# A change to a kernel

A Trainium2 kernel in raw Bass. Each change is traced through the code before it is run; then its result is given, and at the end why.

## The inputs

From the reference program:

~~~python
D_MODEL = 2048
BATCH = 1
SEQ = 256
DEPTH = 1
DEC_BATCH = 8
DEC_SEQ = 8
PAST_LEN = 1024
PAGE_SIZE = 128
HEAD_DIM = 64
ATT_HEADS = (D_MODEL // 2) // HEAD_DIM
ATT_GROUPS = ATT_HEADS // 4
ATT_HPG = ATT_HEADS // ATT_GROUPS
ATT_WIDTH = ATT_HEADS * HEAD_DIM
KV_WIDTH = ATT_GROUPS * HEAD_DIM
N_BRANCH = 3
CMP_BLOCK = 32
CMP_STRIDE = 16
CMP_RATIO = CMP_BLOCK // CMP_STRIDE
CMP_HIDDEN = 256
SEL_BLOCK = 64
N_SEL = 8
WINDOW = 512
Q_BLOCK = 128
HG_KEY = 128
HG_VAL = 128
HG_HEADS = (D_MODEL // 2) // HG_VAL
HG_WIDTH = HG_HEADS * HG_VAL
HG_CHUNK = 64
MIX_WIDTH = ATT_WIDTH + HG_WIDTH
D_FF = 256 * ((8 * D_MODEL // 3 + 255) // 256)
N_BUCKETS = 32
MAX_DISTANCE = 1024
EPS = 1e-6
IN_SPLITS = (ATT_WIDTH, 2 * N_BRANCH * KV_WIDTH, N_BRANCH * ATT_HEADS,
             HG_HEADS * HG_KEY, HG_HEADS * HG_KEY, HG_WIDTH, HG_WIDTH)
D_IN = sum(IN_SPLITS)
kernel_name = 'nsa_hgrn2_macaron_decode_step'
~~~

The reference program's inputs, by name, type and shape:

~~~text
x_prompt: float32 [1, 256, 2048]
x_sample: float32 [8, 8, 2048]
cache_cmp_kv: float32 [1, 80, 128, 2, 4, 64]
cache_slc_kv: float32 [1, 80, 128, 2, 4, 64]
state_win_kv: float32 [1, 8, 512, 2, 4, 64]
state_hgrn: float32 [1, 8, 8, 128, 128]
page_table: int32 [8, 8]
rel_bias_table: float32 [32, 16]
hgrn_lower_bound: float32 [2, 1024]
norm_ffn1: float32 [1, 2048]
w_ffn1_gate_up: float32 [1, 2048, 11264]
w_ffn1_down: float32 [1, 5632, 2048]
norm_mix: float32 [1, 2048]
w_in: float32 [1, 2048, 6704]
q_norm: float32 [1, 4, 4, 64]
k_norm: float32 [1, 3, 4, 64]
w_cmp1: float32 [1, 2, 2, 1024, 256]
b_cmp1: float32 [1, 2, 256]
w_cmp2: float32 [1, 2, 256, 64]
b_cmp2: float32 [1, 2, 64]
attn_out_norm: float32 [1, 1024]
hgrn_out_norm: float32 [1, 8, 128]
w_out: float32 [1, 2048, 2048]
norm_ffn2: float32 [1, 2048]
w_ffn2_gate_up: float32 [1, 2048, 11264]
w_ffn2_down: float32 [1, 5632, 2048]
~~~

## The kernel

This version passes the check below. Parts that the changes do not touch are left out, as marked.

~~~python
from contextlib import ExitStack
import numpy as np
import concourse.bass as bass
from concourse import mybir
F32 = mybir.dt.float32
F32R = mybir.dt.float32r
I32 = mybir.dt.int32
ALU = mybir.AluOpType
ACT = mybir.ActivationFunctionType
AX = mybir.AxisListType
P = 128
D = 2048
KT = D // P
TP, NB, TS = 256, 8, 8
T = TP + NB * TS
DFF = 5632
GROUPS = 2
# ... lines 18 to 20 left out
NPG = PAST // PAGE
HD, HEADS, G = 64, 16, 4
# ... lines 23 to 25 left out
HG = 8
# ... lines 27 to 31 left out
C_CP = C_CS + TS * 64
C_ALL = C_CP + TP * 16
NKS = 1616
# ... lines 35 to 40 stand in the diff
        self.make = make
    def __missing__(self, name):
        self[name] = self.make("s_" + name)
        return self[name]
class Chain:
    def __init__(self, eng, sem):
        self.eng, self.sem, self.base, self.k, self.mark = eng, sem, 0, 0, 0
    def __call__(self, ins):
        ins.then_inc(self.sem, 1)
        self.k += 1
        self.eng.wait_ge(self.sem, self.base + self.k)
# ... lines 52 to 57 left out
def build(nc, io, scr):
    ctx = ExitStack()
    with ctx:
        BASE = 16512
        KB = 1024
        def at(name, off, shape, dt=F32):
            n = 4
            for d in shape[1:]:
                n *= d
            assert off * KB + n <= 207.8 * KB, (name, off, n)
            return nc.alloc_sbuf_tensor_at(name, shape, dt, offset=BASE + -(-int(off * KB) // 32) * 32)
        s = Sems(lambda n: ctx.enter_context(nc.semaphore(n)))
        bank = [ctx.enter_context(nc.psum_tensor(f"bank{i}", [P, 512], F32)) for i in range(8)]
        ident = at("ident", 0, [P, P])
        ones = at("ones", 0.5, [P, P])
        pair_ones = at("pair_ones", 1, [P, P])
        same_gt = at("same_gt", 1.5, [P, P])
        gain1 = at("gain1", 2, [P, KT])
# ... lines 76 to 81 left out
        b1c = at("b1c", 2.3125, [P, 4])
        b2k = at("b2k", 2.34375, [P, 1])
        b2v = at("b2v", 2.375, [64, HD])
        eps_c = at("eps_c", 2.625, [P, 1])
# ... lines 86 to 89 left out
        table = at("table", 3.09375, [33, HEADS])
        ptab = at("ptab", 3.1875, [1, NB * NPG], I32)
# ... lines 92 to 94 left out
        kcs = at("kcs", 4.125, [P, 2, NB * 64])
        vcs = at("vcs", 8.125, [64, NB, G * HD])
        xt = at("xt", 16.125, [P, KT, T])
        xh = at("xh", 36.125, [P, KT, T], F32R)
        xl = at("xl", 56.125, [P, KT, T], F32R)
# ... lines 100 to 105 left out
        sq = at("sq", 195.2, [P, 4, T])
# ... lines 107 to 110 left out
        sqsum = at("sqsum", 202.95, [P, T])
        rt = at("rt", 204.25, [P, T])
        rs = at("rs", 206.5, [P, T])
# ... lines 114 to 120 left out
        xh2 = at("xh2", 140.125, [P, KT, T], F32R)
        xl2 = at("xl2", 160.125, [P, KT, T], F32R)
# ... lines 123 to 142 stand in the diff
        w1p = at("w1p", 90.125, [P, 2, 2, 8, 256])
        chp = at("chp", 122.125, [P, 8, 66])
# ... lines 145 to 187 left out
        am = at("am", 68.125, [P, HG, 64])
        ebl = at("ebl", 67.5, [P, HG, NB])
# ... lines 190 to 196 stand in the diff
        dn = lambda f, g: dict(kind="dn", f=f, g=g, n=2 * KT, body=8, size=HALF * P, m=P)
        phases = [ph(0, g) for g in range(GROUPS) for ph in (gu, dn)]
        phases += [dict(kind="in", t0=0, n=20, body=4, size=D, m=P, col=0),
# ... lines 200 to 204 left out
        for k, ph in enumerate(phases):
# ... lines 206 to 212 left out
        FFN1, MIX_IN, MIX_OUT, FFN2 = phases[:4], phases[4:7], phases[7:8], phases[8:]
        FFN1[-1]["norm"], MIX_OUT[0]["norm"] = 1, 2
        FIRST = dict(h=(hh, hl), sg=sg, ht=ht, tg=tg, tu=tu, rs=rs)
        SECOND = dict(h=(hh2, hl2), sg=sg2, ht=ht2, tg=tg2, tu=tu2, rs=rs2)
# ... lines 217 to 223 stand in the diff
            iters = ph["n"] // ph["body"]
            if ph["norm"]:
                for i in range(iters):
                    do(i, i == iters - 1)
                return
            if iters > 1:
                with eng.Fori(0, iters - 1) as i:
                    do(i, False)
            do(iters - 1, True)
# ... lines 233 to 245 left out
        def load_weights(sp, ph):
            def do(i, last):
                for j in range(ph["body"]):
                    a = ph["n0"] + j
                    sp.wait_ge(s["lo_ready"], a + 1 + ph["body"] * i)
                    dst = wraw[:, a % RAW, 0:ph["size"]].rearrange("p (k m) -> p k m", m=ph["m"])
                    sp.dma_start(dst, w_src(ph, i, j)).then_inc(s[f"raw{a % RAW}"], 16)
            steps(sp, ph, do)
        def split_hi(act, ph, a, i, size):
            act.wait_ge(s[f"raw{a % RAW}"], 16 * (a // RAW + 1) + 16 * (ph["body"] // RAW) * i)
            act.wait_ge(s["tile_done"], a + 1 + ph["body"] * i)
            act.activation(whi[:, a % 2, 0:size], wraw[:, a % RAW, 0:size], ACT.Copy).then_inc(s["hi_ready"], 1)
        def split_lo(dve, ph, a, i, size):
            dve.wait_ge(s["hi_ready"], a + 1 + ph["body"] * i)
            dve.tensor_tensor(wlo[:, a % 2, 0:size], wraw[:, a % RAW, 0:size], whi[:, a % 2, 0:size].bitcast(F32),
                              ALU.subtract).then_inc(s["lo_ready"], 1)
        def size_after(ph, j, last):
            return ph["next"] if last and j == ph["body"] - 1 else ph["size"]
        def act_phase(act, ph):
            def do(i, last):
                for j in range(ph["body"]):
                    a = ph["n0"] + j
                    if size := size_after(ph, j, last):
                        split_hi(act, ph, a + 1, i, size)
                    if ph["kind"] == "gu" and j % 2 == 0:
                        k = ph["pair0"] + j // 2
                        act.wait_ge(s["tg_ready"], k + 1 + 2 * i)
                        act.wait_ge(s["ev"], ph["ev0"] - 1 + j // 2 + 2 * i)
                        act.activation(ph["b"]["sg"][:, k % 2, :], ph["b"]["tg"][:, k % 2, :], ACT.Silu
                                       ).then_inc(s["sg_ready"], 1)
                    if ph["norm"] and (ph["kind"] == "out" or j % 2):
                        q = j if ph["kind"] == "out" else j // 2
# ... lines 278 to 284 stand in the diff
            def do(i, last):
                for j in range(ph["body"]):
# ... lines 287 to 334 left out
        def pe_phase(pe, ph):
            def do(i, last):
                for j in range(ph["body"]):
# ... lines 338 to 348 left out
                    for k in range(kts):
# ... lines 350 to 356 left out
                        mm = pe.matmul(b, wlo[:, a % 2, c], h[:, kk, :], start=False, stop=end)
                    mm.then_inc(s["tile_done"], 1)
            if ph["kind"] == "dn":
                pe.wait_ge(s["ev"], ph["ev0"])
            steps(pe, ph, do)
        def act_split_x(act, k, t):
            hi, lo = NORMS[k]["x"]
            act.activation(hi[:, t, :], xt[:, t, :], ACT.Copy, scale=NORMS[k]["gain"][:, t:t + 1]).then_inc(s["nxh"], 1)
        def dve_split_x(dve, k, t):
            hi, lo = NORMS[k]["x"]
            dve.wait_ge(s["nxh"], KT * k + t + 1)
# ... lines 368 to 410 stand in the diff
        TOK = [(0, P), (P, P), (2 * P, NB * TS)]
        def pe_compress_rows(pe, u, v, src, nch, ready, count):
# ... lines 413 to 427 stand in the diff
                    for j in range(8):
# ... lines 429 to 439 stand in the diff
            else:
                nb, cw = (2, 64) if nch == P else (1, 16)
                for g in range(G):
                    for b in range(nb):
                        o = (g * nb + b) * HD
                        for et in range(2):
                            c0 = g * nch + b * cw
# ... lines 447 to 478 stand in the diff
            for g2 in range(2):
                c = slice(g2 * nch, (g2 + 1) * nch)
                dve.scalar_tensor_tensor(out=dst(g2), in0=kq[0][:, c], scalar=gain_k[:, g2:g2 + 1], in1=kq[3][:, c],
                                         op0=ALU.mult, op1=ALU.mult).then_inc(s["c_kc"], 1)
        def dve_compress_values(dve, u, nch, i):
            dve.wait_ge(s["c_2"], u + 1)
            if nch == P:
                src = bank[7][0:64, :].rearrange("p (g b d) -> p b g d", g=4, b=2)
                for b in range(2):
                    dve.tensor_tensor(vcs[:, bass.ds(2 * i + b, 1), :].rearrange("p o (g d) -> p (o g) d", d=HD),
                                      src[:, b], b2v[:, :].unsqueeze(1).to_broadcast([64, 4, HD]),
                                      ALU.add).then_inc(s["c_vc"], 1)
            else:
# ... lines 492 to 507 stand in the diff
        def act_qk(act):
            act.activation(gsig[:, 0:TP], proj[0:48, T_GATE, 0:TP], ACT.Sigmoid).then_inc(s["g_sig"], 1)
# ... lines 510 to 512 left out
            for x in range(len(QK) + 1):
                if x < len(QK):
                    if x >= 2:
                        act.wait_ge(s["m_ss"], x - 1)
                    act.activation(msq[:, x % 2, :], proj[:, QK[x], :], ACT.Square).then_inc(s["m_sq"], 1)
                if x >= 1:
# ... lines 519 to 521 left out
                    act.activation(mrt[:, (x - 1) % 2, :], bank[(x - 1) % 2][:, 0:T], ACT.Sqrt, scale=1.0 / HD,
                                   bias=eps_c[:, 0:1]).then_inc(s["m_rt"], 1)
# ... lines 524 to 597 left out
        def mix_sync(sp):
# ... lines 599 to 622 left out
            for b in range(NB):
                sp.dma_start(io["o_win_sample"][0, b, 512 - TS:512].rearrange("t v g d -> t (v g d)"),
                             kvt[TS * b:TS * b + TS, 2, 1024:1536]).then_inc(s["kv_out"], 16)
            sp.wait_ge(s["g_sig"], 2)
            sp.dma_start(scr["gates"], gsig[:, TP:T]).then_inc(s["gs_out"], 16)
            sp.wait_ge(s["gs_out"], 16)
# ... lines 629 to 640 stand in the diff
                             ).then_inc(s["tb_ld"], 16)
            for h in range(HEADS):
                r = slice(TS * h, TS * h + TS)
                sp.dma_start(bbr[r, 0:1032], bias_ap(h * C_ALL + 120, [[1, TS], [1, 1032]])).then_inc(s["bb_ld"], 16)
                sp.dma_start(bbr[r, 1032:1552], bias_ap(h * C_ALL + C_WIN, [[1, TS], [1, 520]])).then_inc(s["bb_ld"], 16)
                sp.dma_start(bbr[r, 1552:1616], bias_ap(h * C_ALL + C_CS, [[64, TS], [1, 64]])).then_inc(s["bb_ld"], 16)
            sp.wait_ge(s["a_o"], 16)
            with sp.Fori(0, NB) as b:
                for k in range(NPG):
                    page = sp.value_load(ptab[0:1, bass.ds(NPG * b + k, 1)], min_val=0, max_val=cache_slc.shape[0] - 1)
# ... lines 651 to 655 left out
            sp.wait_ge(s["s_o"], 4 * NB + 1)
# ... lines 657 to 673 left out
        UNITS = [(i, g) for i in range(2) for g in range(G)]
# ... lines 675 to 884 left out
            def do(b, last):
                act.wait_ge(s["s_cm"], b + 1)
                exp(2, 1552, 1616).then_inc(s["s_ce"], 1)
                act.wait_ge(s["s_wm"], b + 1)
                exp(1, 1032, 1552).then_inc(s["s_e"], 1)
                if not last:
                    keys(b + 1)
                act.wait_ge(s["s_sm"], b + 1)
                exp(0, 0, 1032).then_inc(s["s_e"], 1)
                for r in (0, 2):
                    act.wait_ge(s["s_ptr"], 4 * b + r + 1)
                    act.activation(pts[:, r * 512:(r + 1) * 512], bank[r % 2][:, :], ACT.Copy).then_inc(s["s_eva"], 1)
# ... lines 897 to 993 left out
        CH, SUB = 64, 16
        NC = TP // CH
# ... lines 996 to 1353 left out
        def mix_dve(dve):
            link = Chain(dve, s["dve_chain"])
            dve.wait_ge(s["ev"], EV_IN)
# ... lines 1357 to 1364 left out
            dve.sem_inc(s["s_add"], 1)
            dve.sem_inc(s["s_o"], 1)
# ... lines 1367 to 1370 left out
        def mix_pool(pool):
            pool.wait_ge(s["ev"], EV_IN)
            pool.memset(q2[:, :, :, :, :].rearrange("p a b c t -> p (a b c t)"), 0.0).then_inc(s["q2_zero"], 1)
            pool.memset(chp[:, :, 64:66], 0.0).then_inc(s["chp_pad"], 1)
            pool_gates(pool)
# ... lines 1376 to 1432 stand in the diff
            for ph in MIX_OUT + FFN2:
                load_weights(sp, ph)
            mix_sync_end(sp)
# ... lines 1436 to 1441 stand in the diff
                (b2v[:, :], io["b_cmp2"][0, 1].unsqueeze(0).to_broadcast([64, HD])),
                (gain1[:, :], io["norm_ffn1"][0].rearrange("(k p) -> p k", p=P)),
# ... lines 1444 to 1447 left out
                (gain_att[:, :], io["attn_out_norm"][0].rearrange("(k p) -> p k", p=P)),
                (gain_hg[:, :], io["hgrn_out_norm"][0].rearrange("h d -> d h")),
# ... lines 1450 to 1491 stand in the diff
            for ph in MIX_IN:
                act_phase(act, ph)
            mix_act(act)
            split_hi(act, MIX_OUT[0], MIX_OUT[0]["n0"], 0, D)
            for ph in MIX_OUT:
                act_phase(act, ph)
# ... lines 1498 to 1546 stand in the diff
            dve_norm(dve, 1)
# ... lines 1548 to 1553 left out
            dve.wait_ge(s["ev"], FFN2[0]["ev0"])
# ... lines 1555 to 1606 stand in the diff
         ('o_hgrn_sample', (1, NB, HG, P, P))]
def _constants():
# ... lines 1609 to 1619 left out
    seen = np.concatenate([full >= 0, (win >= 0) & (win < 512),
                           np.tile(np.arange(64) < 63, TS), (cp >= 0) & np.tile(np.arange(16) < 15, TP)])
    onehot = np.zeros((33, C_ALL), np.float32)
    onehot[np.where(seen, bucket(dist), 32), np.arange(C_ALL)] = 1.0
# ... lines 1624 to 1630 left out
    cst, bst = 16 * np.arange(64)[:, None], 64 * np.arange(17)[None]
    ov = np.clip(np.minimum(cst + 32, bst + 64) - np.maximum(cst, bst), 0, None) / 32
# ... lines 1633 to 1644 stand in the diff
    for name, shape in _OUTS:
        io[name] = nc.dram_tensor(name, shape, F32, kind="ExternalOutput").ap()
    scr = {"bias": nc.dram_tensor("scratch_bias", (HEADS, C_ALL), F32, kind="Internal").ap(),
# ... lines 1648 to 1651 stand in the diff
~~~

## The check

Each version is built for the chip and then run in the instruction-level simulator with its race detector on. The run must end, and the outputs must be finite and agree with the reference within bounds. A version can fail by a data race, a semaphore race, a deadlock, NaN or inf, wrong values, a read of memory that it has not written, or a refusal by the build. The simulator fills memory that was never written with NaN and refuses most reads of bytes that still belong to an earlier tile.

## Change 1, to the kernel above

~~~diff
--- before.py
+++ after.py
@@ -35,6 +35,7 @@
 RAW = 4
 SLOTS = 5
 N_SMALL = 21
+NB_ROWS = -(-C_ALL // 512)
 class Sems(dict):
     def __init__(self, make):
         super().__init__()
@@ -123,20 +124,20 @@
         hl2 = at("hl2", 180.125, [P, FG, T], F32R)
         sq2 = at("sq2", 180.125, [P, 4, T])
         sqsum2 = at("sqsum2", 185.25, [P, T])
-        w1 = at("w1", 36.125, [P, 2, 2, 8, 256])
-        rows = at("rows", 68.125, [P, 2, 16, 256])
-        ch = [at(f"ch{v}", 100.125 + 16.25 * v, [P, 8, 520]) for v in range(2)]
-        rows_g = at("rows_g", 140.125, [P, 2, G, 16 * HD])
-        hc = at("hc", 132.75, [P, 2, 512])
-        w2 = at("w2", 136.75, [P, 2, 2, HD])
-        kraw = at("kraw", 189, [P, 256])
-        ksq = at("ksq", 190, [P, 256])
-        krt = at("krt", 191, [P, 256])
-        krs = at("krs", 201.2, [P, 256])
-        kq_s = [kraw, ksq, krt, krs]
-        xin = at("xin", 140.125, [P, 3, D])
+        brow = at("brow", 36.125, [HEADS, C_ALL])
+        w1raw = at("w1raw", 76.125, [P, 8, 2, 256])
+        pages = [at(f"pages{k}", 92.125 + 16 * k, [P, 16, G, 8, 8]) for k in range(2)]
+        sq0 = at("sq0", 124.125, [P, 4, T])
+        sqsum0 = at("sqsum0", 129.25, [P, T])
+        rt0 = at("rt0", 130.5, [P, T])
+        hc = at("hc", 132.125, [P, 2, 512])
+        kq_s = [at(f"kq_s{k}", 136.125 + k, [P, 256]) for k in range(4)]
+        w1h = at("w1h", 140.125, [P, 8, 2, 256], F32R)
+        w1l = at("w1l", 156.125, [P, 8, 2, 256], F32R)
+        chh = at("chh", 172.125, [P, 8, 520], F32R)
+        chl = at("chl", 188.375, [P, 8, 520], F32R)
+        w2 = at("w2", 204.75, [P, 2, 2, HD])
         onehot = at("onehot", 172.125, [33, C_ALL])
-        brow = at("brow", 197.125, [HEADS, 2, 512])
         q2 = at("q2", 36.125, [P, 2, 2, 4, T])
         kvt = at("kvt", 56.125, [P, 3, 12 * P])
         rows_p = at("rows_p", 74.125, [16, G, 16 * HD])
@@ -190,7 +191,6 @@
         ebc = at("ebc", 67.75, [P, 4, HG])
         vm_ = at("vm", 116.125, [64, 2, NB, P])
         s0 = at("s0", 36.125, [P, SLOTS, NB, P])
-        so = at("so", 76.125, [P, 3, D])
         block = ctx.enter_context(nc.Block())
         X = lambda a: a.rearrange("p a b -> p (a b)")
         gu = lambda f, g: dict(kind="gu", f=f, g=g, n=2 * FG, body=4, size=D, m=P)
@@ -217,7 +217,7 @@
         for ph in phases:
             ph["b"] = SECOND if ph.get("f") else FIRST
             ph["x"] = (xh2, xl2) if ph.get("f") else (xh, xl)
-        NORMS = [dict(x=(xh, xl), sq=sq, sum=sqsum, rt=rt, rs=rs, gain=gain1),
+        NORMS = [dict(x=(xh, xl), sq=sq0, sum=sqsum0, rt=rt0, rs=rs, gain=gain1),
                  dict(x=(xh, xl), sq=sq, sum=sqsum, rt=rt, rs=rs, gain=gain_mix),
                  dict(x=(xh2, xl2), sq=sq2, sum=sqsum2, rt=rt2, rs=rs2, gain=gain2)]
         def steps(eng, ph, do):
@@ -278,7 +278,7 @@
                         m = 4 * i + q
                         act.wait_ge(s["ev"], ph["ev0"] + m + 1)
                         act_split_x(act, ph["norm"], m)
-                        act.wait_ge(s["nsum"], KT * (ph["norm"] - 1) + m + 1)
+                        act.wait_ge(s["nsum"], KT * ph["norm"] + m + 1)
                         act.activation(NORMS[ph["norm"]]["sq"][:, q, :], xt[:, m, :], ACT.Square).then_inc(s["nsq"], 1)
             steps(act, ph, do)
         def dve_phase(dve, ph):
@@ -368,43 +368,25 @@
             dve.scalar_tensor_tensor(out=lo[:, t, :], in0=xt[:, t, :], scalar=NORMS[k]["gain"][:, t:t + 1],
                                      in1=hi[:, t, :].bitcast(F32), op0=ALU.mult, op1=ALU.subtract).then_inc(s["nxl"], 1)
         def act_norm(act, k):
-            if k == 0:
-                for t in range(KT):
-                    act_split_x(act, 0, t)
-                    if t >= 4:
-                        act.wait_ge(s["nss"], t - 3)
-                    act.activation(sq[:, t % 4, :], xt[:, t, :], ACT.Square).then_inc(s["nsq"], 1)
-            act.wait_ge(s["nss"], KT + k)
-            act.activation(NORMS[k]["rt"][:, :], bank[4][:, 0:T], ACT.Sqrt, scale=1.0 / D, bias=eps_c[:, 0:1]
+            act.wait_ge(s["nss"], k + 1)
+            act.activation(NORMS[k]["rt"][:, :], bank[7][:, 0:T], ACT.Sqrt, scale=1.0 / D, bias=eps_c[:, 0:1]
                            ).then_inc(s["nrt"], 1)
         def pe_norm(pe, k):
-            if k == 0:
-                for t in range(KT):
-                    pe.wait_ge(s["nsq"], t + 1)
-                    pe.matmul(bank[4][:, 0:T], ones[:, :], sq[:, t % 4, :], start=t == 0, stop=t == KT - 1
-                              ).then_inc(s["nss"], 1)
-            else:
-                pe.wait_ge(s["nsum"], KT * k + 4)
-                pe.matmul(bank[4][:, 0:T], ones[:, :], NORMS[k]["sum"][:, :], start=True, stop=True).then_inc(s["nss"], 1)
-            pe.wait_ge(s["nxl"], KT * (k + 1))
-        def pool_squares(pool, ph):
-            k = ph["norm"]
-            pool.wait_ge(s["ev"], ph["ev0"])
+            pe.wait_ge(s["nsum"], KT * (k + 1) + 4)
+            pe.matmul(bank[7][:, 0:T], ones[:, :], NORMS[k]["sum"][:, :], start=True, stop=True).then_inc(s["nss"], 1)
+        def pool_squares(pool, k):
+            if k:
+                pool.wait_ge(s["ev"], (FFN1[-1], MIX_OUT[0])[k - 1]["ev0"])
             if k == 2:
                 pool.wait_ge(s["x_mix"], KT)
             total, sq_ = NORMS[k]["sum"], NORMS[k]["sq"]
             pool.memset(total[:, :], 0.0).then_inc(s["sq_zero"], 1)
-            pool.wait_ge(s["sq_zero"], k)
-            def do(i, last):
-                for q in range(4):
-                    pool.wait_ge(s["nsq"], KT * k + q + 1 + 4 * i)
-                    pool.wait_ge(s["nsum"], KT * (k - 1) + 4 + q + 4 * i)
-                    pool.tensor_tensor(total[:, :], total[:, :], sq_[:, q, :], ALU.add).then_inc(s["nsum"], 1)
-            steps(pool, ph, do)
+            pool.wait_ge(s["sq_zero"], k + 1)
+            for t in range(KT):
+                pool.wait_ge(s["nsq"], KT * k + t + 1)
+                pool.wait_ge(s["nsum"], KT * k + 4 + t)
+                pool.tensor_tensor(total[:, :], total[:, :], sq_[:, t % 4, :], ALU.add).then_inc(s["nsum"], 1)
         def dve_norm(dve, k):
-            if k == 0:
-                for t in range(KT):
-                    dve_split_x(dve, 0, t)
             dve.wait_ge(s["nrt"], k + 1)
             dve.reciprocal(NORMS[k]["rs"][:, :], NORMS[k]["rt"][:, :]).then_inc(s["nrs"], 1)
             dve.wait_ge(s["nrs"], k + 1)
@@ -413,15 +395,14 @@
             pe.wait_ge(s[ready], count)
             for j in range(8):
                 b = bank[j % 4]
-                pe.wait_ge(s["c_ev" + "ad"[j % 2]], 4 * u + j // 2 + 1)
+                pe.wait_ge(s["c_ev" + "ad"[j % 2]], 4 * (u - 8) + j // 2 + 1)
                 for g in range(G):
-                    tr = pe.transpose(b[:, g * nch:(g + 1) * nch],
-                                      (src[0:nch, v, g] if nch == P else src[:, g])[:, j * P:(j + 1) * P], ident[0:nch, 0:nch])
+                    tr = pe.transpose(b[:, g * nch:(g + 1) * nch], src[:, g][:, j * P:(j + 1) * P], ident[0:nch, 0:nch])
                 tr.then_inc(s["c_tr"], 1)
         def pe_compress(pe, u, v, w1v, chv, hcv, w2v, nch):
             cols = 4 * nch
-            pe.wait_ge(s["c_eva"], 4 * u + 4 + 2)
-            pe.wait_ge(s["c_evd"], 4 * u + 4 + 2)
+            pe.wait_ge(s["c_eva"], 4 * (u - 8) + 4 + 2)
+            pe.wait_ge(s["c_evd"], 4 * (u - 8) + 4 + 2)
             for et in range(2):
                 pe.wait_ge(s["c_silu"], 2 * u + et + 1)
                 for r in range(2):
@@ -429,11 +410,13 @@
                         mm = pe.matmul(bank[4 + et][:, 0:cols], w1v[:, r, j, et * P:(et + 1) * P],
                                        chv[:, j, r:r + cols], start=(r, j) == (0, 0), stop=(r, j) == (1, 7))
                 mm.then_inc(s["c_h"], 1)
+            pe_compress_second(pe, u, v, hcv, w2v, nch)
+        def pe_compress_second(pe, u, v, hcv, w2v, nch):
             pe.wait_ge(s["c_silu"], 2 * u + 4)
             if v == 0:
                 for par in range(2):
                     for et in range(2):
-                        rhs = hcv[:, et, 0:cols].rearrange("p (g q c) -> p g q c", g=2, q=2)[:, :, par, :]
+                        rhs = hcv[:, et, 0:4 * nch].rearrange("p (g q c) -> p g q c", g=2, q=2)[:, :, par, :]
                         mm = pe.matmul(bank[6][64 * par:64 * par + 64, 0:2 * nch], w2v[:, 0, et, :], rhs,
                                        start=et == 0, stop=et == 1)
                 mm.then_inc(s["c_2"], 1)
@@ -447,32 +430,42 @@
                             mm = pe.matmul(bank[7][0:cw, o:o + HD], hcv[:, et, c0:c0 + cw], w2v[:, 1, et, :],
                                            start=et == 0, stop=et == 1)
                 mm.then_inc(s["c_2"], 1)
+        def key_sums(nch):
+            return bank[1][:, 0:256] if nch == P else bank[6][:, 256:256 + 2 * nch]
         def pe_compress_norm(pe, k, nch, kq):
             pe.wait_ge(s["c_sq"], k + 1)
-            pe.matmul(bank[6][:, 256:256 + 2 * nch], pair_ones[:, :], kq[1][:, 0:2 * nch], start=True, stop=True
+            pe.matmul(key_sums(nch), pair_ones[:, :], kq[1][:, 0:2 * nch], start=True, stop=True
                       ).then_inc(s["c_ss"], 1)
         def act_compress_rows(act, u, chv, nch):
             for j in range(0, 8, 2):
-                act.wait_ge(s["c_tr"], 8 * u + j + 17)
+                act.wait_ge(s["c_tr"], 8 * (u - 8) + j + 1)
                 act.activation(chv[:, j, 0:4 * nch], bank[j % 4][:, 0:4 * nch], ACT.Copy).then_inc(s["c_eva"], 1)
         def act_compress(act, u, v, hcv, nch):
             for et in range(2):
-                act.wait_ge(s["c_h"], 2 * u + et + 1)
+                act.wait_ge(s["c_h"], 2 * (u - 8) + et + 1)
                 act.activation(hcv[:, et, 0:4 * nch], bank[4 + et][:, 0:4 * nch], ACT.Silu,
                                bias=b1c[:, 2 * v + et:2 * v + et + 1]).then_inc(s["c_silu"], 1)
         def act_compress_norm(act, k, nch, kq):
+            act_compress_square(act, k, nch, kq)
+            act_compress_root(act, k, nch, kq)
+        def act_compress_square(act, k, nch, kq):
             act.wait_ge(s["c_kr"], k + 1)
             act.activation(kq[1][:, 0:2 * nch], kq[0][:, 0:2 * nch], ACT.Square).then_inc(s["c_sq"], 1)
+        def act_compress_root(act, k, nch, kq):
             act.wait_ge(s["c_ss"], k + 1)
-            act.activation(kq[2][:, 0:2 * nch], bank[6][:, 256:256 + 2 * nch], ACT.Sqrt, scale=1.0 / HD,
+            act.activation(kq[2][:, 0:2 * nch], key_sums(nch), ACT.Sqrt, scale=1.0 / HD,
                            bias=eps_c[:, 0:1]).then_inc(s["c_rt"], 1)
         def dve_compress(dve, u, v, chv, nch):
             for j in range(1, 8, 2):
-                dve.wait_ge(s["c_tr"], 8 * u + j + 17)
+                dve.wait_ge(s["c_tr"], 8 * (u - 8) + j + 1)
                 dve.tensor_copy(chv[:, j, 0:4 * nch], bank[j % 4][:, 0:4 * nch]).then_inc(s["c_evd"], 1)
         def dve_compress_keys(dve, u, k, nch, dst, kq):
+            dve_compress_bias(dve, u, nch, kq)
+            dve_compress_scale(dve, k, nch, dst, kq)
+        def dve_compress_bias(dve, u, nch, kq):
             dve.wait_ge(s["c_2"], u + 1)
             dve.tensor_scalar(kq[0][:, 0:2 * nch], bank[6][:, 0:2 * nch], b2k[:, 0:1], None, ALU.add).then_inc(s["c_kr"], 1)
+        def dve_compress_scale(dve, k, nch, dst, kq):
             dve.wait_ge(s["c_rt"], k + 1)
             dve.reciprocal(kq[3][:, 0:2 * nch], kq[2][:, 0:2 * nch]).then_inc(s["c_rs"], 1)
             dve.wait_ge(s["c_rs"], k + 1)
@@ -492,16 +485,136 @@
                 dve.tensor_tensor(vcp[:, :].rearrange("p (g d) -> p g d", d=HD),
                                   bank[7][0:16, 0:256].rearrange("p (g d) -> p g d", d=HD),
                                   b2v[0:16, :].unsqueeze(1).to_broadcast([16, 4, HD]), ALU.add).then_inc(s["c_vc"], 1)
-        def cached_units(eng, rows_of, rest):
-            rows_of(0, 0)
-            with eng.Fori(0, 3) as i:
-                for v in range(2):
-                    rows_of(2 * i + v + 1, 1 - v)
-                    rest(i, v)
-            rows_of(7, 1)
-            rest(3, 0)
-            rest(3, 1)
-        cache_cmp = io["cache_cmp_kv"][0].rearrange("n (c r) v g d -> n c r v (g d)", r=16)
+        UNITS_C = 8
+        def x_tiles(u):
+            return range(KT * (u - 1) // 6, KT * u // 6) if 1 <= u <= 6 else range(0)
+        def sync_cached(sp):
+            def unit(u):
+                v, i = u // 4, u % 4
+                for k in range(16):
+                    page = sp.value_load(ptab[0:1, 16 * i + k:16 * i + k + 1], min_val=0, max_val=cache_cmp.shape[0] - 1)
+                    if k == 0 and u >= 2:
+                        sp.wait_ge(s["c_lo"], 8 * (u - 1))
+                    sp.dma_start(pages[u % 2][:, k].rearrange("p g j c -> p (g j c)"),
+                                 cache_cmp[bass.ds(page, 1), v].rearrange("n p e -> (n p) e")
+                                 ).then_inc(s[f"rows_ld{u % 2}"], 16)
+            def first_layer(v, half):
+                return sp.dma_start(w1raw[:, 4 * half:4 * half + 4].rearrange("p j r e -> p (j r e)"),
+                                    io["w_first"][v, :, 2048 * half:2048 * half + 2048])
+            sp.dma_start(ident[:, :], io["c_ident"]).then_inc(s["ld_ident"], 16)
+            sp.dma_start(ptab[:, :], io["page_table"].rearrange("b n -> (b n)").unsqueeze(0)).then_inc(s["ld_pt"], 16)
+            first_layer(0, 0).then_inc(s["w1_ld0"], 16)
+            sp.wait_ge(s["ld_pt"], 16)
+            unit(0)
+            first_layer(0, 1).then_inc(s["w1_ld1"], 16)
+            sp.dma_start(xt[:, :, :], io["x_t"].rearrange("(k p) t -> p k t", p=P)).then_inc(s["ld_x"], 16)
+            for u in range(1, UNITS_C):
+                unit(u)
+                if u == 2:
+                    for half in range(2):
+                        sp.wait_ge(s["w1_lo"], 8)
+                        first_layer(1, half).then_inc(s[f"w1_ld{half}"], 16)
+        def act_first_layer(act, v, j):
+            act.wait_ge(s[f"w1_ld{j // 4}"], 16 * v + 16)
+            if v:
+                act.wait_ge(s["c_j"], 8 * 3 + j + 1)
+            act.activation(w1h[:, j], w1raw[:, j], ACT.Copy).then_inc(s["w1_hi"], 1)
+        def dve_first_layer(dve, v, j):
+            dve.wait_ge(s["w1_hi"], 8 * v + j + 1)
+            dve.tensor_tensor(w1l[:, j], w1raw[:, j], w1h[:, j].bitcast(F32), ALU.subtract
+                              ).then_inc(s["w1_lo"], 1)
+        def page_columns(u, j):
+            return pages[u % 2][:, :, :, j, :].rearrange("p n g c -> p g n c")
+        def chunk_columns(a, j):
+            return a[:, j, 0:512].rearrange("p (g n c) -> p g n c", g=G, n=16)
+        def act_cached(act):
+            for u in range(UNITS_C + 1):
+                for t in x_tiles(u):
+                    if t == 0:
+                        act.wait_ge(s["ld_x"], 16)
+                        act.wait_ge(s["b_out"], 16)
+                    act_split_x(act, 0, t)
+                    act.wait_ge(s["nsum"], t + 1)
+                    act.activation(sq0[:, t % 4, :], xt[:, t, :], ACT.Square).then_inc(s["nsq"], 1)
+                for j in range(8) if u < UNITS_C else ():
+                    if u % 4 == 0:
+                        act_first_layer(act, u // 4, j)
+                    if j == 0:
+                        act.wait_ge(s[f"rows_ld{u % 2}"], 256 * (u // 2) + 256)
+                    if u:
+                        act.wait_ge(s["c_j"], 8 * (u - 1) + j + 1)
+                    act.activation(chunk_columns(chh, j), page_columns(u, j), ACT.Copy).then_inc(s["c_hi"], 1)
+                if u == UNITS_C - 1:
+                    act_norm(act, 0)
+                    act.wait_ge(s["c_lo"], 8 * UNITS_C)
+                    split_hi(act, FFN1[0], 0, 0, D)
+                if u:
+                    act.wait_ge(s["c_j"], 8 * u)
+                    if u >= 2:
+                        act.wait_ge(s["c_2"], u - 1)
+                    for et in range(2):
+                        act.activation(hc[:, et, :], bank[cached_bank(u - 1) + et][:, :], ACT.Silu,
+                                       bias=b1c[:, 2 * ((u - 1) // 4) + et:2 * ((u - 1) // 4) + et + 1]
+                                       ).then_inc(s["c_silu"], 1)
+                if 2 <= u < 6:
+                    act_compress_square(act, u - 2, P, kq_s)
+                if 3 <= u < 7:
+                    act_compress_root(act, u - 3, P, kq_s)
+        def cached_bank(u):
+            return 4 - 2 * (u % 2)
+        def dve_cached(dve):
+            for u in range(UNITS_C + 2):
+                for t in x_tiles(u):
+                    dve_split_x(dve, 0, t)
+                for j in range(8) if u < UNITS_C else ():
+                    if u % 4 == 0:
+                        dve_first_layer(dve, u // 4, j)
+                    dve.wait_ge(s["c_hi"], 8 * u + j + 1)
+                    dve.tensor_tensor(chunk_columns(chl, j), page_columns(u, j), chunk_columns(chh, j).bitcast(F32),
+                                      ALU.subtract).then_inc(s["c_lo"], 1)
+                if u == UNITS_C - 1:
+                    dve_norm(dve, 0)
+                    split_lo(dve, FFN1[0], 0, 0, D)
+                if 2 <= u < 6:
+                    dve_compress_bias(dve, u - 2, P, kq_s)
+                elif u >= 6:
+                    dve_compress_values(dve, u - 2, P, u - 6)
+                if 3 <= u < 7:
+                    c = slice((u - 3) * P, (u - 2) * P)
+                    dve_compress_scale(dve, u - 3, P, lambda g2: kcs[:, g2, c], kq_s)
+        def pe_cached(pe):
+            for u in range(UNITS_C):
+                b0 = cached_bank(u)
+                if u >= 2:
+                    pe.wait_ge(s["c_silu"], 2 * u)
+                for j in range(8):
+                    if u % 4 == 0:
+                        pe.wait_ge(s["w1_lo"], 2 * u + j + 1)
+                    pe.wait_ge(s["c_lo"], 8 * u + j + 1)
+                    for r in range(2):
+                        for et in range(2):
+                            e = slice(et * P, (et + 1) * P)
+                            hi, lo = chh[:, j, r:r + 512], chl[:, j, r:r + 512]
+                            pe.matmul(bank[b0 + et][:, :], w1h[:, j, r, e], hi, start=(j, r) == (0, 0), stop=False)
+                            pe.matmul(bank[b0 + et][:, :], w1h[:, j, r, e], lo, start=False, stop=False)
+                            mm = pe.matmul(bank[b0 + et][:, :], w1l[:, j, r, e], hi, start=False, stop=(j, r) == (7, 1))
+                    mm.then_inc(s["c_j"], 1)
+                if u == UNITS_C - 1:
+                    pe_norm(pe, 0)
+                if u:
+                    pe_cached_second(pe, u - 1)
+                if 2 <= u < 6:
+                    if u > 2:
+                        pe.wait_ge(s["c_rt"], u - 2)
+                    pe_compress_norm(pe, u - 2, P, kq_s)
+            pe_cached_second(pe, UNITS_C - 1)
+        def pe_cached_second(pe, u):
+            if 0 < u < 4:
+                pe.wait_ge(s["c_kr"], u)
+            if u > 4:
+                pe.wait_ge(s["c_vc"], 2 * (u - 4))
+            pe_compress_second(pe, u, u // 4, hc, w2, P)
+        cache_cmp = io["cache_cmp"]
         cache_slc = io["cache_slc_kv"][0].rearrange("n t v g d -> n t v (g d)")
         QK = list(range(8)) + [T_SLC, T_SLC + 1, T_WIN, T_WIN + 1]
         EV_IN = MIX_IN[-1]["ev1"]
@@ -629,12 +742,12 @@
             for k, br in enumerate((1, 2, 0)):
                 sp.dma_start(gates_s[:, k, :], scr["gates"].rearrange("(r h) (t b) -> r (h t) b", r=3, b=NB)[br]
                              ).then_inc(s["gs_ld"], 16)
-            sp.wait_ge(s["c_tr"], 8 * 9 + 16)
+            sp.wait_ge(s["c_tr"], 8)
             for g in range(G):
                 sp.dma_start(rows_p[:, g, :].rearrange("c (r d) -> c r d", d=HD), prompt_rows[:, :, 1, g, :]
                              ).then_inc(s["rows_p"], 16)
             sp.wait_ge(s["c_vc"], 9)
-            sp.wait_ge(s["b_all"], 1)
+            sp.wait_ge(s["b_out"], 16)
             sp.dma_start(tb[:, :, :], bias_ap(0, [[1, P], [C_ALL, HEADS], [1, 256]])).then_inc(s["tb_ld"], 16)
             for i in range(2):
                 sp.dma_start(cpb[:, i, :, :], bias_ap(C_CP + i * P * 16, [[16, P], [C_ALL, HEADS], [1, 16]])
@@ -1376,57 +1489,16 @@
             pool_sample(pool)
             pool_hgrn(pool)
             pool_mixnorm(pool)
-        def out_group(idx):
-            return idx // 4, idx % 4
-        def pe_out(pe):
-            pe.wait_ge(s["ev"], phases[-1]["ev1"])
-            for idx in range(12):
-                i, q = out_group(idx)
-                t0, nt = TOK[i]
-                if idx >= 4:
-                    pe.wait_ge(s["y_ev" + "ad"[idx % 2]], idx // 2 - 1)
-                for k in range(4):
-                    tr = pe.transpose(bank[idx % 4][0:nt, k * P:(k + 1) * P], xt[:, 4 * q + k, t0:t0 + nt], ident[:, :])
-                tr.then_inc(s["y_tr"], 1)
-        def copy_out(eng, par, copy):
-            for idx in range(par, 12, 2):
-                i, q = out_group(idx)
-                nt = TOK[i][1]
-                eng.wait_ge(s["y_tr"], idx + 1)
-                copy(so[0:nt, i, q * 512:(q + 1) * 512], bank[idx % 4][0:nt, :]).then_inc(s["y_ev" + "ad"[par]], 1)
         def mix_sync_end(sp):
-            for i, (t0, nt) in enumerate(TOK):
-                sp.wait_ge(s["y_eva"], 2 * i + 2)
-                sp.wait_ge(s["y_evd"], 2 * i + 2)
-                dst = io["o_y_prompt"][0, t0:t0 + nt] if i < 2 else io["o_y_sample"].rearrange("b t d -> (b t) d")
-                sp.dma_start(dst, so[0:nt, i, :]).then_inc(s["y_out"], 16)
-            sp.wait_ge(s["y_out"], 48)
-        def mix_act_end(act):
-            copy_out(act, 0, lambda o, a: act.activation(o, a, ACT.Copy))
-        def mix_dve_end(dve):
-            copy_out(dve, 1, dve.tensor_copy)
-        def mix_pe_end(pe):
-            pe_out(pe)
+            for m0, m1 in ((0, 8), (8, 12), (12, 14), (14, 15), (15, 16)):
+                sp.wait_ge(s["ev"], phases[-1]["ev0"] + m1)
+                sp.dma_start(io["o_y"].rearrange("(k p) t -> p k t", p=P)[:, m0:m1], xt[:, m0:m1, :]).then_inc(s["y_out"], 16)
+            sp.wait_ge(s["y_out"], 16 * 5)
         @block.sync
         def _(sp):
-            sp.dma_start(ident[:, :], io["c_ident"]).then_inc(s["ld_ident"], 16)
-            sp.dma_start(ptab[:, :], io["page_table"].rearrange("b n -> (b n)").unsqueeze(0)).then_inc(s["ld_pt"], 16)
-            sp.wait_ge(s["ld_pt"], 16)
-            with sp.Fori(0, 4) as i:
-                for v in range(2):
-                    for k in range(16):
-                        page = sp.value_load(ptab[0:1, bass.ds(16 * i + k, 1)], min_val=0,
-                                             max_val=cache_cmp.shape[0] - 1)
-                        if k == 0:
-                            sp.wait_ge(s["rows_re"], 2 * i + v + 1)
-                        sp.dma_start(rows[8 * k:8 * k + 8, v, :, :],
-                                     cache_cmp[bass.ds(page, 1), :, :, v, :].rearrange("n c r e -> (n c) r e")
-                                     ).then_inc(s[f"rows_ld{v}"], 16)
-            sp.wait_ge(s["c_tr"], 8 * 8 + 16)
-            for i, (t0, nt) in enumerate(TOK):
-                src = io["x_prompt"][0, t0:t0 + nt] if i < 2 else io["x_sample"].rearrange("b t d -> (b t) d")
-                sp.dma_start(xin[0:nt, i, :], src).then_inc(s["ld_x"], 16)
-            sp.wait_ge(s["c_vc"], 8)
+            sync_cached(sp)
+            sp.wait_ge(s["w1_lo"], 16)
+            sp.wait_ge(s["c_lo"], 8 * (UNITS_C - 1))
             for ph in FFN1 + MIX_IN:
                 load_weights(sp, ph)
             mix_sync(sp)
@@ -1436,6 +1508,7 @@
         @block.scalar
         def _(act):
             small = [
+                (table[0:32, :], io["rel_bias_table"]), (onehot[:, :], io["c_onehot"]),
                 (w2[:, :, :, :].rearrange("p v t d -> p (v t) d"), io["w_cmp2"][0].rearrange("v (t p) d -> p (v t) d", p=P)),
                 (b1c[:, :], io["b_cmp1"][0].rearrange("v (t p) -> p (v t)", p=P)),
                 (b2k[0:64, :], io["b_cmp2"][0, 0].unsqueeze(1)), (b2k[64:128, :], io["b_cmp2"][0, 0].unsqueeze(1)),
@@ -1450,42 +1523,21 @@
                 (lowb[:, :, :], io["hgrn_lower_bound"].rearrange("l (h p) -> p l h", p=P)),
                 (same_gt[:, :], io["c_same"]), (pair_ones[:, :], io["c_pair"]), (mask_s[:, :], io["c_mask"]),
                 (gsel[:, :], io["c_seq"]), (caus[:, 0:64], io["c_causal"]), (overlap[:, :], io["c_overlap"]),
-                (table[0:32, :], io["rel_bias_table"]),
-                (onehot[:, :], io["c_onehot"]),
             ]
-            for dst, src in small:
-                act.dma_start(dst, src, allow_slow_non_contiguous=True).then_inc(s["ld_small"], 16)
+            for n, (dst, src) in enumerate(small):
+                act.dma_start(dst, src, allow_slow_non_contiguous=True).then_inc(s["ld_table" if n < 2 else "ld_small"], 16)
             assert len(small) == N_SMALL
-            act.dma_start(w1[:, :, :, :, :].rearrange("p v r j e -> p (v r) j e"),
-                          io["w_cmp1"][0].rearrange("v r (j p) e -> p (v r) j e", p=P)).then_inc(s["ld_w1"], 16)
-            act.wait_ge(s["ld_small"], 16 * N_SMALL)
-            act.wait_ge(s["consts"], 5)
-            for k in range(-(-C_ALL // 512)):
+            for k in range(NB_ROWS):
                 nk = min(512, C_ALL - 512 * k)
                 act.wait_ge(s["b_mm"], k + 1)
-                if k >= 2:
-                    act.wait_ge(s[f"b_out{k % 2}"], 16 * (k // 2))
-                act.activation(brow[:, k % 2, 0:nk], bank[k % 2][0:HEADS, 0:nk], ACT.Copy).then_inc(s["b_row"], 1)
-                act.wait_ge(s["b_row"], k + 1)
-                act.dma_start(scr["bias"][:, 512 * k:512 * k + nk], brow[:, k % 2, 0:nk]).then_inc(s[f"b_out{k % 2}"], 16)
+                act.activation(brow[:, 512 * k:512 * k + nk], bank[k % 2][0:HEADS, 0:nk], ACT.Copy).then_inc(s["b_row"], 1)
+            act.wait_ge(s["b_row"], NB_ROWS)
+            act.dma_start(scr["bias"], brow[:, :]).then_inc(s["b_out"], 16)
             act.sem_inc(s["c_eva"], 2)
             act.sem_inc(s["c_silu"], 2)
-            def act_unit(i, v):
-                act_compress(act, 2 * i + v, v, hc, P)
-                if v == 0:
-                    act_compress_norm(act, i, P, kq_s)
-            cached_units(act, lambda u, v: act_compress_rows(act, u, ch[v], P), act_unit)
-            for k in range(KT):
-                act.wait_ge(s["x_tr"], k + 1)
-                act.activation(xt[:, k, :], bank[k % 4][:, 0:T], ACT.Copy).then_inc(s["x_ready"], 1)
-            for k in range(2):
-                act.wait_ge(s[f"b_out{k}"], 16 * ((-(-C_ALL // 512) + 1 - k) // 2))
-            act.sem_inc(s["b_all"], 1)
-            act.wait_ge(s["c_kc"], 8)
-            act.wait_ge(s["x_ready"], KT)
-            act.wait_ge(s["c_vc"], 8)
-            split_hi(act, FFN1[0], 0, 0, D)
-            act_norm(act, 0)
+            act.wait_ge(s["ld_small"], 16 * (N_SMALL - 2))
+            act.wait_ge(s["consts"], 3)
+            act_cached(act)
             for ph in FFN1:
                 act_phase(act, ph)
             act_norm(act, 1)
@@ -1498,49 +1550,33 @@
             act_norm(act, 2)
             for ph in FFN2:
                 act_phase(act, ph)
-            mix_act_end(act)
         @block.gpsimd
         def _(pool):
             pool.memset(table[32:33, :], NEG).then_inc(s["consts"], 1)
             pool.wait_ge(s["consts"], 1)
             pool.memset(ones[:, :], 1.0).then_inc(s["consts"], 1)
             pool.memset(eps_c[:, :], EPS).then_inc(s["consts"], 1)
-            pool.memset(ch[0][:, :, 512:520], 0.0).then_inc(s["consts"], 1)
-            pool.memset(ch[1][:, :, 512:520], 0.0).then_inc(s["consts"], 1)
-            pool.wait_ge(s["consts"], 5)
-            pool.sem_inc(s["rows_re"], 2)
-            with pool.Fori(0, 4) as i:
-                for v in range(2):
-                    pool.wait_ge(s[f"rows_ld{v}"], 256 * i + 256)
-                    pool.wait_ge(s["c_tr"], 16 * i + 8 * v + 8)
-                    view = rows[:, v].rearrange("p r (g d) -> p g r d", d=HD)
-                    pool.tensor_tensor(rows_g[:, v].rearrange("p g (r d) -> p g r d", d=HD), view,
-                                       ones[:, 0:64].unsqueeze(1).unsqueeze(1).to_broadcast([P, G, 16, HD]), ALU.mult
-                                       ).then_inc(s["rows_re"], 1)
+            pool.sem_inc(s["nsum"], 4)
+            pool_squares(pool, 0)
             for b in range(NB):
                 pool.dma_start(io["o_win_sample"][0, b, 0:512 - TS].rearrange("t v g d -> t (v g d)"),
                                io["state_win_kv"][0, b, TS:512].rearrange("t v g d -> t (v g d)")
                                ).then_inc(s["win_moved"], 16)
-            pool.sem_inc(s["nsum"], 4)
-            pool_squares(pool, FFN1[-1])
+            pool_squares(pool, 1)
             mix_pool(pool)
-            pool_squares(pool, MIX_OUT[0])
+            pool_squares(pool, 2)
             pool.wait_ge(s["win_moved"], 16 * NB)
         @block.vector
         def _(dve):
             dve.sem_inc(s["c_evd"], 2)
             dve.sem_inc(s["lo_ready"], 4)
             dve.sem_inc(s["ev"], 4)
-            dve.wait_ge(s["consts"], 5)
-            dve.wait_ge(s["ld_small"], 16 * N_SMALL)
-            def dve_unit(i, v):
-                if v == 0:
-                    dve_compress_keys(dve, 2 * i, i, P, lambda g2: kcs[:, g2, bass.ds(i * P, P)], kq_s)
-                else:
-                    dve_compress_values(dve, 2 * i + 1, P, i)
-            cached_units(dve, lambda u, v: dve_compress(dve, u, v, ch[v], P), dve_unit)
-            split_lo(dve, FFN1[0], 0, 0, D)
-            dve_norm(dve, 0)
+            dve.wait_ge(s["consts"], 3)
+            dve.wait_ge(s["ld_small"], 16 * (N_SMALL - 2))
+            dve.wait_ge(s["b_mm"], NB_ROWS)
+            for a in (chh, chl):
+                dve.memset(a[:, :, 512:520].bitcast(F32), 0.0).then_inc(s["ch_pad"], 1)
+            dve_cached(dve)
             for ph in FFN1:
                 dve_phase(dve, ph)
             dve.wait_ge(s["ev"], MIX_IN[0]["ev0"])
@@ -1555,52 +1591,41 @@
             dve_norm(dve, 2)
             for ph in FFN2:
                 dve_phase(dve, ph)
-            mix_dve_end(dve)
         @block.tensor
         def _(pe):
             pe.sem_inc(s["tile_done"], 2)
-            pe.sem_inc(s["c_tr"], 16)
-            pe.wait_ge(s["ld_ident"], 16)
-            pe.wait_ge(s["ld_small"], 16 * N_SMALL)
-            pe.wait_ge(s["consts"], 5)
-            for k in range(-(-C_ALL // 512)):
+            pe.wait_ge(s["ld_table"], 32)
+            pe.wait_ge(s["consts"], 3)
+            for k in range(NB_ROWS):
                 nk = min(512, C_ALL - 512 * k)
                 if k >= 2:
                     pe.wait_ge(s["b_row"], k - 1)
                 pe.matmul(bank[k % 2][0:HEADS, 0:nk], table[:, :], onehot[:, 512 * k:512 * k + nk], start=True, stop=True
                           ).then_inc(s["b_mm"], 1)
-            pe.wait_ge(s["b_row"], -(-C_ALL // 512))
-            pe.wait_ge(s["ld_w1"], 16)
-            def pe_unit(i, v):
-                pe_compress(pe, 2 * i + v, v, w1[:, v], ch[v], hc, w2, P)
-                if v == 0:
-                    pe_compress_norm(pe, i, P, kq_s)
-            cached_units(pe, lambda u, v: pe_compress_rows(pe, u, v, rows_g, P, "rows_re", u + 3), pe_unit)
-            pe.wait_ge(s["ld_x"], 48)
-            for k in range(KT):
-                if k >= 4:
-                    pe.wait_ge(s["x_ready"], k - 3)
-                for i, (t0, nt) in enumerate(TOK):
-                    tr = pe.transpose(bank[k % 4][:, t0:t0 + nt], xin[0:nt, i, k * P:(k + 1) * P], ident[0:nt, 0:nt])
-                tr.then_inc(s["x_tr"], 1)
-            pe_norm(pe, 0)
+            pe.wait_ge(s["b_row"], NB_ROWS)
+            pe.wait_ge(s["ld_ident"], 16)
+            pe.wait_ge(s["ld_small"], 16 * (N_SMALL - 2))
+            pe.wait_ge(s["ch_pad"], 2)
+            pe_cached(pe)
+            pe.wait_ge(s["nxl"], KT)
             for ph in FFN1:
                 pe_phase(pe, ph)
             pe_norm(pe, 1)
+            pe.wait_ge(s["nxl"], 2 * KT)
             for ph in MIX_IN:
                 pe_phase(pe, ph)
             mix_pe(pe)
             for ph in MIX_OUT:
                 pe_phase(pe, ph)
             pe_norm(pe, 2)
+            pe.wait_ge(s["nxl"], 3 * KT)
             for ph in FFN2:
                 pe_phase(pe, ph)
-            mix_pe_end(pe)
-_INS = ['x_prompt', 'x_sample', 'cache_cmp_kv', 'cache_slc_kv', 'state_win_kv', 'state_hgrn', 'page_table',
+_INS = ['cache_slc_kv', 'state_win_kv', 'state_hgrn', 'page_table',
         'rel_bias_table', 'hgrn_lower_bound', 'norm_ffn1', 'w_ffn1_gate_up', 'w_ffn1_down', 'norm_mix', 'w_in',
         'q_norm', 'k_norm', 'w_cmp1', 'b_cmp1', 'w_cmp2', 'b_cmp2', 'attn_out_norm', 'hgrn_out_norm', 'w_out',
         'norm_ffn2', 'w_ffn2_gate_up', 'w_ffn2_down']
-_OUTS = [('o_y_prompt', (1, TP, D)), ('o_y_sample', (NB, TS, D)), ('o_cmp_prompt', (1, 1, TP, 2, G, HD)),
+_OUTS = [('o_y', (D, T)), ('o_cmp_prompt', (1, 1, TP, 2, G, HD)),
          ('o_slc_prompt', (1, 1, TP, 2, G, HD)), ('o_win_prompt', (1, 1, TP, 2, G, HD)),
          ('o_hgrn_prompt', (1, 1, HG, P, P)), ('o_cmp_sample', (1, NB, TS, 2, G, HD)),
          ('o_slc_sample', (1, NB, TS, 2, G, HD)), ('o_win_sample', (1, NB, 512, 2, G, HD)),
@@ -1633,12 +1658,18 @@
     ov[63] = 0
     return {"c_ident": np.eye(P, dtype=np.float32), "c_same": same, "c_pair": pair, "c_mask": mask.astype(np.float32),
             "c_seq": seq, "c_causal": causal, "c_overlap": ov.astype(np.float32), "c_onehot": onehot}
+def _layouts(inputs):
+    x = np.concatenate([np.asarray(inputs[n]).reshape(-1, D) for n in ("x_prompt", "x_sample")])
+    c = np.asarray(inputs["cache_cmp_kv"])[0].reshape(-1, 8, 8, 2, 2, G, HD)
+    w = np.asarray(inputs["w_cmp1"])[0].reshape(2, 2, 8, P, 256)
+    return [("w_first", np.ascontiguousarray(w.transpose(0, 3, 2, 1, 4).reshape(2, P, 4096))), ("x_t", np.ascontiguousarray(x.T)),
+            ("cache_cmp", np.ascontiguousarray(c.transpose(0, 4, 3, 6, 5, 2, 1).reshape(-1, 2, P, G * 64)))]
 def kernel(**inputs):
     import concourse.bacc as _bacc
     from concourse.bass_utils import run_bass_kernel_spmd as _run
     nc = _bacc.Bacc("TRN2", target_bir_lowering=False, num_devices=1)
     arrays, io = {}, {}
-    named = [(n, np.ascontiguousarray(inputs[n])) for n in _INS] + list(_constants().items())
+    named = [(n, np.ascontiguousarray(inputs[n])) for n in _INS] + list(_constants().items()) + _layouts(inputs)
     for name, a in named:
         arrays[f"in_{name}"] = a
         io[name] = nc.dram_tensor(f"in_{name}", a.shape, mybir.dt.from_np(a.dtype), kind="ExternalInput").ap()
@@ -1648,4 +1679,5 @@
            "gates": nc.dram_tensor("scratch_gates", (48, NB * TS), F32, kind="Internal").ap()}
     build(nc, io, scr)
     r = _run(nc, [arrays], core_ids=[0])
-    return tuple(r.results[0][name] for name, _ in _OUTS)
+    y = np.ascontiguousarray(r.results[0]["o_y"].T)
+    return (y[:TP].reshape(1, TP, D), y[TP:].reshape(NB, TS, D)) + tuple(r.results[0][name] for name, _ in _OUTS[1:])
~~~

### Trace

1. The hunks in order.
 - NB_ROWS names ceil(C_ALL/512).
 - SBUF map: w1, rows, ch, rows_g, kraw.., xin and the old brow go. New: brow 36.125, w1raw 76.125, pages 92.125/108.125, sq0 124.125, sqsum0, rt0, hc 132.125, kq_s 136.125, w1h/w1l 140.125/156.125, chh 172.125, chl 188.375, w2 204.75. onehot stays at 172.125. `so` goes.
 - NORMS[0] uses sq0/sqsum0/rt0; `nsum` counts gain KT; the norm sum moves from bank 4 to bank 7, and pool_squares covers k=0.
 - Compress helpers: unit offset `u - 8`, split functions, key_sums in bank 1 for nch == P.
 - The cached pass is rewritten for sync, act, dve and pe.
 - mix_sync waits, the output path, engine bodies, I/O lists and host layouts change.

2. Space. chl: 8*520*4 = 16640 B = 16.25 KiB, from 188.375 to 204.625; w2 is 2*2*64*4 = 1 KiB, from 204.75 to 205.75. rs at 206.5 holds 1280 B, ending 207.75, under 207.8. chh ends 188.375, exactly chl's start. pages: 16*4*64*4 = 16 KiB each: 92.125–108.125–124.125. sq0: 4*320*4 = 5 KiB to 129.125, then sqsum0 at 129.25 to 130.5, rt0 to 131.75, hc 132.125–136.125, kq_s to 140.125. w1raw 16 KiB ends 92.125. These fit each other.

3. brow. C_ALL is partly hidden. The old onehot at 172.125 was followed by brow at 197.125, so C_ALL*4 is at most 25 KiB, 6400 columns. C_CP = C_CS + 512 and C_ALL adds 4096, consistent. brow then spans 36.125 to about 61.1, inside xh and xl (xh from 36.125, xl from 56.125). act_split_x writes xh after `act.wait_ge(s["b_out"], 16)` in t == 0; dve writes xl after `nxh`. Closed by that wait.

4. onehot against chh, chl and w2. onehot, 172.125 to at most 197.125, is read by PE through b_mm. chh and chl pads are memset by DVE after `b_mm >= NB_ROWS`. Act writes chh after `b_row >= NB_ROWS`, which follows b_mm. The chl subtraction is DVE, later. w2 at 204.75 lies above onehot, so its early load is clear of it. But do xt, sq (195.2–200.2), sqsum 202.95, rt 204.25–205.5 touch these? rt overlaps w2, sq and sqsum overlap chl. They are written for norm 1, after FFN1; w2 may still be read by the prompt units (u = 8, 9) in MIX.

5. Is w2 destroyed before the prompt compress uses it? pe_compress for u = 8 and 9 takes a w2v argument in a left-out line. rt spans 204.25 KiB to 205.5 KiB; w2 spans 204.75 to 205.75. act_norm(act, 1) writes `NORMS[1]["rt"]` over T columns on all 128 partitions, clobbering w2's first 0.75 KiB. Formerly w2 sat at 136.75, under hh/ht or the weight areas, whose positions are hidden; the FFN1 phase there would equally have overwritten it. The kernel has w1p at 90.125 and chp separately, `prompt` copies, and lines 145–187 may hold a w2p loaded anew. The old xh2 at 140.125 and old w2 inside 136.75–137.75 cannot show survival. The deciding lines are left out, so this gives no finding.

6. PE/ACT/DVE counts. c_j gets 8 per unit, so `c_j >= 8(u-1)+j+1` before ACT rewrites chh[:, j]. Reads at r = 1 use column 512, in the pad, zeroed under ch_pad. DVE rewrites chl[:, j] after c_hi of the unit, hence after c_j. Pages: unit u reuses slot u%2 at u >= 2, waiting `c_lo >= 8(u-1)`, so unit u-2 is split by DVE, and ACT's reading precedes it through c_hi. Semaphore rows_ld: 16*16 = 256 per unit; slot 0's next unit is issued only after c_lo, which follows the wait for the earlier 256. Closed.

7. First layer. w_first shape (2,128,4096); half = 2048 = 4*2*256. w1_ld0 at 16 then 32. Second load waits w1_lo >= 8, all v=0 subtractions. act waits c_j >= 25+j for w1h[:, j] rewritten at u = 4; PE has finished unit 3 slice j. PE waits at u = 4 `w1_lo >= 8+j+1`; 2u = 8 matches. w1l is DVE after w1_hi. The issue order on sync: u = 2 loads pages, then waits w1_lo; no cycle, since unit 0's pages and both v=0 halves of the first layer are already queued.

8. Bank use. cached_bank: even u 4/5, odd u 2/3. PE at u waits `c_silu >= 2u`; c_silu starts at 2 and gains 2 per unit, so 2u means unit u-2 evacuated. hc has a single buffer: ACT writes for u-1 after `c_2 >= u-1`, i.e. second of u-2. pe second(u-1) waits c_silu 2(u-1)+4 = 2+2u: correct. Bank 6: second for u = 1..3 waits `c_kr >= u`, so bias of u-1 read. Bank 7 for u > 4: c_vc >= 2(u-4), two per value unit. For u = 4, bank 7 holds norm? pe_norm(0) occurs at u = 7 in bank 7, before pe_cached_second(6).

9. Is bank 7 free then? At PE u = 7, pe_norm(pe, 0) writes bank[7][:, 0:T] with start=True. Earlier, at u = 6, pe_cached_second(5) wrote values into bank 7, read by DVE dve_compress_values(5) at DVE u = 7, i > after `dve_norm(dve, 0)`. DVE order at u = 7: splits, then `dve_norm` waits `nrt >= 1`, then split_lo, then `dve_compress_values(dve, 5, P, 1)` reads bank 7. nrt comes from ACT's Sqrt, which needs nss from pe_norm. So the norm matmul is forced before unit 5's values are read. PE before pe_norm has no c_vc wait for unit 5: the second for u = 5 only waited c_vc >= 2.

10. Does any line save unit 5's values? pe_cached_second(5) runs in PE iteration u = 6 (`pe_cached_second(pe, u - 1)`), writing all 512 columns of partitions 0–63 of bank 7 (o = (g*2+b)*64). Indices on the DVE: u = 6 handles unit 4, u = 7 handles unit 5, u = 8 unit 6, u = 9 unit 7. So unit 5 is read at DVE u = 7, after dve_norm. The norm matmul writes columns 0:320 on 128 partitions first. The DVE then adds b2v to sums of squares in columns 0:320, i.e. g = 0, 1 and g = 2, b = 0. nch == P branch takes bank[7] directly, so no other copy exists.

11. The order is complete: PE second(5) → pe_norm in PE order → nss → ACT Sqrt → nrt → DVE reciprocal → DVE values(5). Nothing is concurrent there: ACT's read of bank 7 precedes DVE's through nrt, and second(6) waits `c_vc >= 4`, after DVE. So no race, only loss. The Trainium skill states that a `first_mm` matmul overwrites its output. vcs for sequences 2 and 3 then receives a sum of squares over D = 2048, of order thousands unless x is small, plus bias: finite and far off.

12. Other places, briefly. ACT at u = 7: act_norm waits nss = 1, which PE reaches after unit 7's c_j, itself fed by ACT's c_hi before; second(6) comes after. split_hi writes whi after c_lo 64. The kq_s order: square(u-2) in ACT precedes root(u-3), while kq[1] is rewritten after c_kr; DVE runs bias(u-2) before scale(u-3), so kq[0] of unit u-3 is overwritten before `in0=kq[0]` of scale.

13. That second place: at DVE u = 3, `dve_compress_bias(dve, 1, ...)` writes kq_s[0], then `dve_compress_scale(dve, 0, ...)` reads kq[0]. Unit 0's key would be scaled from unit 1's raw keys. Both use the same kq_s list with no second slot. The bias write of unit 1 waits c_2 >= 2 only and precedes scale 0 in DVE order; c_rt >= 1 arrives from ACT. So kcs for units 0–2 is wrong too: keys of unit 1 with unit 0's norm, and the DVE read follows its own write without a semaphore of its own. ACT waits `c_kr`, and scale waits `c_rt >= 1` from ACT root(0). ACT performs square(1) before root(0) at u = 3, waiting c_kr >= 2, so c_rt does carry the write's completion. This write and this read are ordered, hence values rather than a race for this pair.

14. Forecast. Two forced orderings corrupt finite data on every schedule: kq_s[0] overwritten before its scale, and bank 7 overwritten by the norm before unit 5's values leave. Every edge around both is ordered by c_kr, c_rt, nss, nrt and c_vc, so neither a race nor a stop is expected first. The cached keys and values feed the sample outputs, so wrong values are the expected first failure.

Verdict before the run: it gives wrong values (chance of passing: 6 in 100).

### Result

The version failed with a data race.

~~~text
RaceCondition: Single-core race (core 0)
WRITE(kq_s1_113) without proper synchronization with prior op READ(kq_s1_113) which is PE instruction #310, but this WRITE is only synchronized with PE instructions through #309.
Prior Instruction I-8146 :  PE Matmult wait:S[s_c_sq]>=1 out=[dt.float32@bank1_set:[[512, 128], [1, 256]]] in=[dt.float32@kq_s1_113_set:[[256, 128], [1, 256]], dt.float32@pair_ones_51_set:[[128, 128], [1, 128]]] start_tensor_calc=True stop_tensor_calc=True tile_size=(128, 128) tile_position=(0, 0)  update:S[s_c_ss]++1
Current Instruction I-3337 : ACT Activation wait:S[s_c_kr]>=2 out=[dt.float32@kq_s1_113_set:[[256, 128], [1, 256]]] in=[dt.float32@kq_s0_112_set:[[256, 128], [1, 256]], 0, 1, 0] func=ActivationFunctionType.Square  update:S[s_c_sq]++1
~~~

## Trying a fix

ACT `act_compress_square` for key unit 1, waiting `s_c_kr>=2`, writes kq_s1 while PE instruction #310, `pe_compress_norm` for unit 0, may still read it. `c_kr` of 2 follows `c_2` of 2, the second layer of unit 1, which PE issues just before #310: hence #309. `c_ss`, awaited in `act_compress_root`, covers the read, and the change's `act_cached` puts that root after the square. `dve_cached` has the same slip: bias overwrites kq_s[0] before the older unit's scale reads it. Root and scale must come first, which needs no second buffers. Bank 7 is a like loss: `pe_norm(pe, 0)` overwrites unit 5's values, which DVE reads only after `dve_norm`. Norm 0 needs a free bank; bank 0 is idle there.

~~~diff
--- before.py
+++ after.py
@@ -370,9 +370,9 @@
         def act_norm(act, k):
             act.wait_ge(s["nss"], k + 1)
-            act.activation(NORMS[k]["rt"][:, :], bank[7][:, 0:T], ACT.Sqrt, scale=1.0 / D, bias=eps_c[:, 0:1]
+            act.activation(NORMS[k]["rt"][:, :], bank[7 if k else 0][:, 0:T], ACT.Sqrt, scale=1.0 / D, bias=eps_c[:, 0:1]
                            ).then_inc(s["nrt"], 1)
         def pe_norm(pe, k):
             pe.wait_ge(s["nsum"], KT * (k + 1) + 4)
-            pe.matmul(bank[7][:, 0:T], ones[:, :], NORMS[k]["sum"][:, :], start=True, stop=True).then_inc(s["nss"], 1)
+            pe.matmul(bank[7 if k else 0][:, 0:T], ones[:, :], NORMS[k]["sum"][:, :], start=True, stop=True).then_inc(s["nss"], 1)
         def pool_squares(pool, k):
             if k:
@@ -557,8 +557,8 @@
                                        bias=b1c[:, 2 * ((u - 1) // 4) + et:2 * ((u - 1) // 4) + et + 1]
                                        ).then_inc(s["c_silu"], 1)
+                if 3 <= u < 7:
+                    act_compress_root(act, u - 3, P, kq_s)
                 if 2 <= u < 6:
                     act_compress_square(act, u - 2, P, kq_s)
-                if 3 <= u < 7:
-                    act_compress_root(act, u - 3, P, kq_s)
         def cached_bank(u):
             return 4 - 2 * (u % 2)
@@ -576,11 +576,12 @@
                     dve_norm(dve, 0)
                     split_lo(dve, FFN1[0], 0, 0, D)
+                if 3 <= u < 7:
+                    c = slice((u - 3) * P, (u - 2) * P)
+                    dve_compress_scale(dve, u - 3, P, lambda g2: kcs[:, g2, c], kq_s)
+                    dve.wait_ge(s["c_kc"], 2 * (u - 2))
                 if 2 <= u < 6:
                     dve_compress_bias(dve, u - 2, P, kq_s)
                 elif u >= 6:
                     dve_compress_values(dve, u - 2, P, u - 6)
-                if 3 <= u < 7:
-                    c = slice((u - 3) * P, (u - 2) * P)
-                    dve_compress_scale(dve, u - 3, P, lambda g2: kcs[:, g2, c], kq_s)
         def pe_cached(pe):
             for u in range(UNITS_C):
~~~

Root k now waits for the norm matmul before square k+1, and scale k ends before bias k+1. No cycle arises: root k needs only PE's previous iteration. Each scale adds two to `c_kc`, so the new wait is met if nothing else changes that count. Bank 0's sums are read before `c_silu` lets PE reach FFN1. The main risk is a hidden fault at the handover to FFN1, where DVE still reads bank 7, or in left-out placements. Chance of passing: 66 in 100.

The patched version passed the check.

The pass shows that the reordering and the move to bank 0 together satisfy the check; the patched version was not run on a chip. This cures the race and the two value losses that the code forces, though no run tested a hunk alone. It gives up the overlap between one key unit's norm and the next unit's square and bias, and keeps the rest of the change. The `c_kc` wait may be more order than needed.

## Why change 1 failed

A slot's next write must be ordered after its reader's completion, by the reader's own signal or by one that is ordered after it; a count raised by an instruction that PE issued before that reader does not cover it. In the old kernel `act_compress_norm` ran square and root of one unit together, so the `c_ss` wait always preceded the next square. The Trainium skill's architecture page has engines meet only at semaphores, so a chip could feed the sum mixed squares; not run.

The trace in hindsight. Steps 12 and 14 went wrong. Step 12 says "`kq[1]` is rewritten after `c_kr`" and stops, without asking whether `c_kr` also covers PE's read. Step 13 holds for the pair it traces, but it tests only `kq[0]`, and step 14 then concluded from it and from bank 7 that "neither a race nor a stop is expected first". Listing the readers of `kq[1]` shows `pe_compress_norm`, whose only signal is `c_ss`.

Step 4 also misdates a write: `FFN1[-1]["norm"]` is 1, so `sq` and `sqsum` of norm 1 are filled during FFN1's last phase, not after FFN1; `chl` has no reader left by then. Its remark that the prompt units may still read `w2` rests on a left-out line, and the patched version keeps `w2` under `rt` and passes, so that overlap did no harm that the check sees.

The two value faults of steps 9 to 11 and 13 do follow from the printed code. No run shows them, since the race stopped the first one and the patched version has neither: scale goes first with a `c_kc` wait, and norm 0 uses bank 0.

To carry over. When a change software-pipelines stages that share single-slot scratch, list every engine that reads each slot and check that the next unit's write is ordered after that reader's completion, by its own signal or by one that follows it; the signal of an instruction issued just before the reader is not enough.
